# A change to a kernel

A Trainium2 kernel in Tile. Each change is traced through the code before it is run; then its result is given, and at the end why.

## The inputs

From the reference program:

~~~python
D_MODEL = 1024
BATCH = 1
SEQ = 256
DEPTH = 4
DEC_BATCH = 1
DEC_SEQ = 64
PAST_LEN = 256
CHUNK = 64
N_MIXERS = 3
N_RET = (DEPTH + 2) // 3
N_POOL = (DEPTH + 1) // 3
N_ATT = DEPTH // 3
D_FF = 2816
EPS = 1e-6
RET_HEADS = 4
RET_DK = D_MODEL // RET_HEADS
RET_DV = 2 * D_MODEL // RET_HEADS
ROPE_BASE = 10000.0
POOL_WINDOWS = (2, 4, 8, 16)
POOL_GROUPS = 4
POOL_GC = D_MODEL // POOL_GROUPS
POOL_BUF = 15
ATT_HEADS = 16
ATT_HD = D_MODEL // ATT_HEADS
LEFT_CHUNKS = 8
BAND_ROWS = LEFT_CHUNKS * CHUNK
REL_MIN = -(CHUNK - 1)
REL_MAX = 256
REL_SIZE = REL_MAX - REL_MIN + 1
NEG_INF = -1e30
kernel_name = 'hybrid_streaming_encoder_step'
F32 = jnp.float32
_drawn_inputs = setup_inputs
def setup_inputs(seed: int = 0) -> dict:
    key = jax.random.key(seed)
    ks = jax.random.split(key, 26)
    def nrm(k, shape, scale):
        return jax.random.normal(k, shape, F32) * scale
    wc = min(BAND_ROWS, PAST_LEN)
    d = D_MODEL
    return {
        'x_prompt': nrm(ks[0], (BATCH, SEQ, d), 1.0),
        'x_sample': nrm(ks[1], (DEC_BATCH, DEC_SEQ, d), 1.0),
        'c_prompt': nrm(ks[2], (BATCH, d), 1.0),
        'c_sample': nrm(ks[3], (DEC_BATCH, d), 1.0),
        'state_ret': nrm(ks[4], (N_RET, DEC_BATCH, RET_HEADS, RET_DK, RET_DV), 0.5),
        'state_pool': nrm(ks[5], (N_POOL, DEC_BATCH, POOL_BUF, d), 1.0),
        'cache_att_k': nrm(ks[6], (N_ATT, DEC_BATCH, wc, ATT_HEADS, ATT_HD), 1.0),
        'cache_att_v': nrm(ks[7], (N_ATT, DEC_BATCH, wc, ATT_HEADS, ATT_HD), 1.0),
        'norm_g': 1.0 + nrm(ks[8], (DEPTH, 3, d), 0.02),
        'ada_w': nrm(ks[9], (DEPTH, d, 9 * d), 0.5 * d ** -0.5),
        'ada_b': nrm(ks[10], (DEPTH, 9 * d), 0.02),
        'ffn1_w_in': nrm(ks[11], (DEPTH, d, 2 * D_FF), d ** -0.5),
        'ffn1_w_out': nrm(ks[12], (DEPTH, D_FF, d), D_FF ** -0.5),
        'ffn2_w_in': nrm(ks[13], (DEPTH, d, 2 * D_FF), d ** -0.5),
        'ffn2_w_out': nrm(ks[14], (DEPTH, D_FF, d), D_FF ** -0.5),
        'ret_w_in': nrm(ks[15], (N_RET, d, 6 * d), d ** -0.5),
        'ret_w_out': nrm(ks[16], (N_RET, 2 * d, d), (2 * d) ** -0.5),
        'ret_gn_g': 1.0 + nrm(ks[17], (N_RET, RET_HEADS, RET_DV), 0.02),
        'pool_w': nrm(ks[18], (N_POOL, POOL_GROUPS, POOL_GC, POOL_GC), POOL_GC ** -0.5),
        'pool_b': nrm(ks[19], (N_POOL, d), 0.02),
        'pool_scale': 1.0 + nrm(ks[20], (N_POOL, d), 0.02),
        'att_w_qkv': nrm(ks[21], (N_ATT, d, 3 * d), d ** -0.5),
        'att_w_o': nrm(ks[22], (N_ATT, d, d), d ** -0.5),
        'att_q_g': 1.0 + nrm(ks[23], (N_ATT, ATT_HD), 0.02),
        'att_k_g': 1.0 + nrm(ks[24], (N_ATT, ATT_HD), 0.02),
        'att_rel_bias': nrm(ks[25], (N_ATT, ATT_HEADS, REL_SIZE), 0.5),
    }
def setup_inputs(seed=0):
    import zlib
    import numpy as np
    out = dict(_drawn_inputs(seed))
    spreads = {}
    factors = {'cache_att_k': 2.8, 'ret_gn_g': 8.0, 'pool_b': 4.746, 'pool_scale': 8.0, 'att_q_g': 8.0}
    for name, (base, spread) in spreads.items():
        noise = np.random.default_rng([zlib.crc32(name.encode()), seed]).standard_normal(out[name].shape)
        drawn = base * np.exp(spread * noise) if base else spread * noise
        out[name] = __import__('jax').numpy.asarray(drawn.astype(out[name].dtype))
    for name, factor in factors.items():
        out[name] = (out[name] * factor).astype(out[name].dtype)
    return out
~~~

## The kernel

This version passes the check below. Parts that the changes do not touch are left out, as marked.

~~~python
import heapq
from collections import deque
from contextlib import ExitStack
import numpy as np
import concourse.bass as bass
import concourse.tile as tile
from concourse import mybir
from concourse._compat import with_exitstack
F32 = mybir.dt.float32
F32R = mybir.dt.float32r
I32 = mybir.dt.int32
AF = mybir.ActivationFunctionType
ALU = mybir.AluOpType
AX = mybir.AxisListType
PSUM = bass.MemoryType.PSUM
P = 128
D = 1024
KT = D // P
NP_, NS = 256, 64
NT = NP_ + NS
SEQS = ((0, NP_), (NP_, NT))
TOKT = ((0, 128), (128, 256), (256, 320))
NB = NT + 2
# ... lines 24 to 28 left out
RH, RDK, RDV = 4, 256, 512
WINDOWS = (2, 4, 8, 16)
NBUF = 15
NPAIR = 8
HD = 64
REL_MIN, REL_MAX = -63, 256
NEG = -1e30
GAMMA = [1.0 - 2.0 ** (-5.0 - h) for h in range(RH)]
# ... lines 37 to 46 stand in the diff
def sub_tiles(kind, layer):
    j = layer // 3
    out = []
    if kind in ("ffn1", "ffn2"):
        wi, wo = kind + "_w_in", kind + "_w_out"
        for m in range(FT):
# ... lines 53 to 56 left out
            for kt in range(FT):
                out.append((wo, layer, kt, m * P))
    elif kind == "ret":
        for h in range(RH):
            for base, n, w in ((0, 2, RDK), (D, 2, RDK), (2 * D, 4, RDV), (4 * D, 4, RDV)):
# ... lines 62 to 68 stand in the diff
                for m in range(2):
                    out.append(("pool_w", (j, g), kt, m * P))
    else:
        for hp, part in att_columns():
# ... lines 73 to 89 stand in the diff
        starts.append(n)
        n += len(sub_tiles(kind, layer)) // 8
    return starts, n
def ada_plan(subs):
    starts, total = chunk_starts(subs)
    due, room = {}, [0.0] * total
    for n, (kind, layer) in enumerate(subs):
        w_in = {"ffn1": 44, "ffn2": 44, "ret": 48, "att": 24, "pool": 0}[kind]
        due[3 * n + 2] = starts[n] + w_in
        if n + 1 < len(subs):
# ... lines 100 to 102 left out
        for c in range(size):
            if 3 <= c < size - 2:
                room[starts[n] + c] = (ROOM_IN if c < w_in else ROOM_OUT)[kind[:3]]
# ... lines 106 to 117 left out
    at = 1.0
    for i, v in enumerate(on_pe):
        rest = min((due[u] - 2 - at) / (KT / PE_STEP * (k + 1)) for k, u in enumerate(on_pe[i:]))
        for kt in range(0, KT, PE_STEP):
            plan.setdefault(int(at), []).append(("a", v, kt))
            at += max(0.0, rest)
    return plan
def ada_layout(subs):
    return {v: what for todo in ada_plan(subs).values() for what, v, _ in todo} | {0: "a", 1: "a"}
class Consts:
    def __init__(self):
        self.at, self.parts, self.n = {}, [], 0
    def add(self, name, a):
        a = np.asarray(a, np.float32).reshape(P, -1)
        self.at[name] = (self.n, self.n + a.shape[1])
        self.parts.append(a)
        self.n += a.shape[1]
def constants():
# ... lines 136 to 142 left out
    own = (np.arange(P) >= NP_ - NPOOL + P) & (np.arange(P) < NT - NPOOL + P)
# ... lines 144 to 146 left out
def tables():
    c = Consts()
    half = RDK // 2
    inv = np.float32(10000.0) ** (-np.arange(half, dtype=np.float32) / np.float32(half))
    ang = np.arange(NT, dtype=np.float32)[None, :] * inv.astype(np.float32)[:, None]
# ... lines 152 to 161 left out
    c.add("qdec", np.broadcast_to(g ** (np.arange(NS) + 1.0)[None, None, :], (P, RH, NS)))
    return c
def windows():
    out = np.zeros((P, 4, 448))
    for g, w in enumerate(WINDOWS):
# ... lines 167 to 171 left out
        for i in range(NS):
# ... lines 173 to 176 left out
            out[first + NT + 1, g, c] = min(i + 1, w) / w - 1.0
    return out.astype(np.float32)
CONSTS, TABLES = constants(), tables()
class Stream:
    def __init__(self, k, subs):
        self.k, self.nc = k, k.nc
        self.plan = ada_plan(subs)
        _, self.total = chunk_starts(subs)
        self.units = [("a", 1, kt) for kt in range(KT)]
        self.units += [("a", 0, kt) for kt in range(6)] + [("m", 0)] + [("a", 0, kt) for kt in range(6, 8)]
        self.units += [("m", c) for c in range(1, min(AHEAD, self.total))]
        for n in range(self.total):
            todo = self.plan.get(n, [])
            if n + AHEAD < self.total:
                self.units.append(("m", n + AHEAD))
            self.units += [("a", v, i + kt) for what, v, i in todo if what == "a" for kt in range(PE_STEP)]
# ... lines 193 to 196 left out
        self.chunk, self.pos = -1, 8
        for _ in range(NRAW):
            self.load()
    def load(self):
        if self.next_load >= len(self.units):
            return
        u = self.units[self.next_load]
        self.next_load += 1
        t = self.k.raw.tile([P, 1024], F32, tag="raw", name="raw")
        src = self.k.wmain[u[1]] if u[0] == "m" else self.k.wada[u[1], u[2]]
        self.nc.sync.dma_start(out=t, in_=src)
        self.loaded.append((u, t))
# ... lines 209 to 218 left out
    def split_lo(self, c):
        if c < self.total:
            hi, t = self.split_t[c]
            lo = self.k.split.tile([P, 1024], F32R, tag="lo", name="lo")
            self.nc.vector.tensor_tensor(out=lo, in0=t, in1=hi.bitcast(F32), op=ALU.subtract)
            self.load()
            self.split_t[c][1] = lo
    def next_tile(self):
        return self.next_tiles(1)
    def next_tiles(self, n):
        if self.pos == 8:
            self.split_t.pop(self.chunk, None)
            self.chunk += 1
            self.pos = 0
            self.split_hi(self.chunk + AHEAD)
            self.k.tick()
            for what, v, i in self.plan.get(self.chunk, []):
# ... lines 236 to 243 stand in the diff
        hi, lo = self.split_t[self.chunk]
        s = slice(self.pos * P, (self.pos + n) * P)
        self.pos += n
        return hi[:, s], lo[:, s]
class Kernel:
    def __init__(self, ctx, tc, a, subs):
        self.tc, self.nc, self.a = tc, tc.nc, a
        self.subs = subs
# ... lines 252 to 258 stand in the diff
        self.mod = ctx.enter_context(tc.tile_pool(name="mod", bufs=4))
        self.small = ctx.enter_context(tc.tile_pool(name="small", bufs=2))
        self.twin = ctx.enter_context(tc.tile_pool(name="twin", bufs=NTWIN))
        self.wide = ctx.enter_context(tc.tile_pool(name="wide", bufs=NWIDE))
        self.mm = ctx.enter_context(tc.tile_pool(name="mm", bufs=2, space=PSUM))
        self.wk = ctx.enter_context(tc.tile_pool(name="wk", bufs=3, space=PSUM))
        self.adap = ctx.enter_context(tc.tile_pool(name="adap", bufs=1, space=PSUM))
        def load(name, shape):
            t = one.tile(shape, F32, tag=name, name=name)
            self.nc.sync.dma_start(out=t, in_=a[name])
            return t
        nc = self.nc
        self.ct = load("ct", [P, KT, 2])
        self.x = load("xt", [P, KT, NT])
        self.norm_g = load("norm_gt", [P, 3 * DEPTH, KT, 1])
        self.ada_b = load("ada_bt", [P, 9 * DEPTH, KT, 1])
        cst = load("cst", [P, CONSTS.n])
        self.ident, self.blk, self.ones = cst[:, 0:P], cst[:, P:P + 2], cst[:, P + 2:P + 3]
        self.own, self.rest = cst[:, P + 3:P + 4], cst[:, P + 4:P + 5]
        def load_late():
            tab = load("tab", [P, TABLES.n])
            self.vecs = load("vecs", [P, 52])
            def const(name, *dims):
                lo, hi = TABLES.at[name]
                ap = tab[:, lo:hi]
                return ap.rearrange("p (a b) -> p a b", b=dims[1]) if dims else ap
            self.cos, self.sin = const("cos"), const("sin")
            self.dec, self.kdec = const("dec", RH, 256), const("kdec", RH, 3)
            self.qdec = const("qdec", RH, NS)
        self.load_late = load_late
        self.cb = one.tile([P, 2, D], F32, tag="cb", name="cb")
        self.junk = one.tile([P, D], F32, tag="junk", name="junk")
        self.xh = one.tile([P, KT, NPOOL], F32R, tag="xh", name="xh")
        self.xl = one.tile([P, KT, NPOOL], F32R, tag="xl", name="xl")
        self.rx = one.tile([P, NPOOL], F32, tag="rx", name="rx")
        self.acc = one.tile([P, 384], F32, tag="acc", name="acc")
        self.cpad = one.tile([P, KT, 32], F32, tag="cpad", name="cpad")
        nc.vector.memset(self.rx, 1.0)
        nc.vector.memset(self.acc, 0.0)
        nc.vector.memset(self.cpad, 0.0)
        self.modv = {}
        self.ada_ps = None
    def mm3(self, out, hi, lo, xh, xl, start, stop):
        t = self.nc.tensor
        t.matmul(out=out, lhsT=hi, rhs=xh, start=start, stop=False)
# ... lines 304 to 318 stand in the diff
        return self.wide.tile([P, NT], F32, tag="wide", name=name)
    def parts(self, src):
        t = self.twins("part", F32R)
        hi, lo = t[:, 0, 0:NT], t[:, 1, 0:NT]
        self.nc.scalar.activation(out=hi, in_=src, func=AF.Copy)
        self.nc.vector.tensor_tensor(out=lo, in0=src, in1=hi.bitcast(F32), op=ALU.subtract)
        return hi, lo
    def parts_later(self, src, done):
        t = self.twins("part", F32R)
        hi, lo = t[:, 0, 0:NT], t[:, 1, 0:NT]
# ... lines 329 to 332 left out
        self.at(1, rest)
# ... lines 334 to 346 left out
    def at(self, delay, f):
        self.queued += 1
        heapq.heappush(self.queue, (self.now + delay, self.queued, f))
    def after_norm(self, delay, f):
        self.at(max(delay, self.rx_at - self.now), f)
    def tick(self):
        self.now += 1
        while self.queue and self.queue[0][0] <= self.now:
# ... lines 355 to 358 left out
    def ada_pe(self, v, kts):
        nc = self.nc
        for kt in kts:
            if kt == 0:
                self.ada_ps = self.adap.tile([P, 256], F32, tag="ada", name="ada")
            t = self.stream.take(("a", v, kt))
# ... lines 365 to 367 left out
            self.stream.load()
        if kts[-1] == KT - 1:
            tr = self.small.tile([P, KT, 32], F32, tag="adat", name="adat", bufs=1)
# ... lines 371 to 373 left out
    def ada_dve(self, v, i):
# ... lines 375 to 377 left out
        t = self.stream.take(("d", v, i))
        for s in range(2):
            nc.vector.scalar_tensor_tensor(out=self.junk, in0=t, scalar=1.0, in1=self.cb[:, s], op0=ALU.mult,
                                           op1=ALU.mult, accum_out=self.modv[v][:, i, s:s + 1])
        self.stream.load()
        if i == KT - 1:
            self.ada_end(v, self.modv[v], self.modv[v])
    def ada_end(self, v, o, src):
# ... lines 386 to 389 left out
        kind = self.subs[n][0]
# ... lines 391 to 396 left out
    def operand_hi(self, n, t):
        g = self.modv[3 * n + 1]
        for s, (b, e) in enumerate(SEQS):
            self.nc.scalar.activation(out=self.xh[:, t, b:e], in_=self.x[:, t, b:e], func=AF.Copy,
                                      scale=g[:, t, s:s + 1])
    def operand_lo(self, n, t):
        g = self.modv[3 * n + 1]
        for s, (b, e) in enumerate(SEQS):
# ... lines 405 to 407 left out
    def square(self, t):
        sq = self.acc if t == 0 else self.single("sq")
        self.nc.scalar.activation(out=sq[:, 0:NT], in_=self.x[:, t, :], func=AF.Square)
        return sq
    def add_square(self, t, sq):
        if t:
            self.nc.vector.tensor_tensor(out=self.acc[:, 0:NT], in0=self.acc[:, 0:NT], in1=sq[:, 0:NT], op=ALU.add)
    def shift_columns(self, n):
        nc = self.nc
        b = self.modv[3 * n]
        nc.scalar.activation(out=self.xh[:, :, NT:NB], in_=b, func=AF.Copy)
        nc.vector.tensor_tensor(out=self.xl[:, :, NT:NB], in0=b, in1=self.xh[:, :, NT:NB].bitcast(F32), op=ALU.subtract)
    def rstd(self, cols):
        ps = self.wk.tile([P, 512], F32, tag="wk", name="stat")
        for k, (b, e) in enumerate(cols):
            self.nc.tensor.matmul(out=ps[:, k:k + 1], lhsT=self.acc[:, b:e], rhs=self.ones, start=True, stop=True)
        m = self.small.tile([P, 3], F32, tag="m3", name="m3")
        self.nc.vector.tensor_scalar(out=m, in0=ps[:, 0:3], scalar1=1.0 / D, scalar2=EPS, op0=ALU.mult, op1=ALU.add)
        return self.rsqrt(m, 3)
    def begin(self):
        nc = self.nc
        st = {}
        def stat():
            st["y"] = self.rstd(tuple((P * k, P * k + P) for k in range(3)))
        def spread():
            y = st["y"]
            ps = self.wk.tile([P, 512], F32, tag="wk", name="rps")
            for k, (b, e) in enumerate(TOKT):
                nc.tensor.matmul(out=ps[:, b:e], lhsT=y[:, k:k + 1].to_broadcast([P, P]), rhs=self.ident[:, 0:e - b],
                                 start=True, stop=True)
            nc.vector.tensor_copy(out=self.rx[:, 0:NT], in_=ps[:, 0:NT])
        self.at(5, stat)
        self.at(8, spread)
        self.rx_at = self.now + 8
    def residual(self, n, m, ps, gain=None):
        nc = self.nc
        self.finish_operand()
        g = self.modv[3 * n + 2] if gain is None else gain
        for s, (b, e) in enumerate(SEQS):
            nc.vector.scalar_tensor_tensor(out=self.x[:, m, b:e], in0=ps[:, b:e], scalar=g[:, m, s:s + 1],
                                           in1=self.x[:, m, b:e], op0=ALU.mult, op1=ALU.add)
        self.after_residual(n, m)
    def after_residual(self, n, m):
        if n + 1 == len(self.subs):
# ... lines 452 to 458 left out
        self.unfinished = rest
        if m == KT - 1:
            self.finish_operand()
        else:
            self.at(1, self.finish_operand)
    def finish_operand(self):
        f, self.unfinished = self.unfinished, None
        if f is not None:
            f()
    def project(self, ps, ncol=NB):
        for kt in range(KT):
            hi, lo = self.stream.next_tile()
# ... lines 471 to 477 left out
    def shifted(self, t, func=AF.Identity):
        for s, (b, e) in enumerate(SEQS):
            self.nc.scalar.activation(out=t[:, b:e], in_=t[:, b:e], func=func, bias=t[:, NT + s:NT + s + 1])
        return t
    def ffn(self, n):
        nc = self.nc
        hid = []
        def evac(ps):
# ... lines 486 to 492 stand in the diff
        self.begin()
        for m in range(FT):
            ps = self.banks()
            for kt in range(KT):
                for i in range(2):
                    hi, lo = self.stream.next_tile()
                    self.mm3(ps[:, i, 0:NB], hi, lo, self.xh[:, kt, 0:NB], self.xl[:, kt, 0:NB], kt == 0, kt == KT - 1)
            self.after_norm(1, lambda ps=ps: evac(ps))
        for m in range(KT):
            po = self.bank()
            for kt in range(FT):
                hi, lo = self.stream.next_tile()
                if m == 0 and kt == 0:
                    if n + 1 < len(self.subs):
# ... lines 507 to 510 left out
                self.mm3(po[:, 0:NT], hi, lo, h, l, kt == 0, kt == FT - 1)
            self.residual(n, m, po)
    def retention(self, n, layer):
        nc, a, j = self.nc, self.a, layer // 3
        with self.tc.tile_pool(name=f"ret{n}", bufs=2) as rp:
            y1 = [None] * (4 * RH)
# ... lines 517 to 523 stand in the diff
        vt = rp.tile([P, 3, RDV], F32, tag="vt", name="vt", bufs=1)
        kd = rp.tile([P, 3, RDK], F32, tag="kd", name="kd", bufs=1)
        sd = rp.tile([P, 448], F32, tag="sd", name="sd", bufs=1)
        qd = rp.tile([P, 2, NS], F32, tag="qd", name="qd", bufs=1)
        mv = self.small.tile([P, 3, 2], F32, tag="mv", name="mv")
        def wk():
            return self.wk.tile([P, 512], F32, tag="wk", name="wk")
        def linear(ps, dst):
            dst += [self.shifted(t) for t in self.normed(ps)]
        def gated(ps):
            g.extend(self.shifted(t, AF.Silu) for t in self.normed(ps))
        def rotate(z):
            z0, z1 = (t[:, 0:NT] for t in z)
            r = self.twins("rot")
            r0, r1 = r[:, 0, 0:NT], r[:, 1, 0:NT]
# ... lines 539 to 548 left out
        def k_rows(ts):
            ps = wk()
            for i, t in enumerate(ts):
                b, e = TOKT[t]
                for d in range(2):
                    nc.tensor.transpose(out=ps[0:e - b, 256 * i + P * d:256 * i + P * d + P], in_=k[d][:, b:e],
                                        identity=self.ident)
            for i, t in enumerate(ts):
                for b, e, o in halves(t):
                    nc.scalar.activation(out=kd[o:o + e, t, :], in_=ps[b:e, 256 * i:256 * i + 256], func=AF.Copy,
                                         scale=self.kdec[b:e, h, t:t + 1])
        def v_rows(t):
            b, e = TOKT[t]
            ps = wk()
            for i in range(4):
                nc.tensor.transpose(out=ps[0:e - b, P * i:P * i + P], in_=v[i][:, b:e], identity=self.ident)
            for b, e, o in halves(t):
                nc.scalar.activation(out=vt[o:o + e, t, :], in_=ps[b:e, :], func=AF.Copy)
        def scores():
            ps = wk()
# ... lines 569 to 576 left out
            for d in range(2):
                nc.vector.tensor_tensor(out=qd[:, d], in0=q[d][:, NP_:NT], in1=self.qdec[:, h, :], op=ALU.mult)
        def attend(t):
            if t == 0:
                nc.vector.memset(mv, 1.0)
            r = TOKT[t][1] - TOKT[t][0]
            ps = wk()
            pairs = (((sd[:, 0:128], vt[:, 0]),), ((sd[:, 128:256], vt[:, 0]), (sd[:, 256:384], vt[:, 1])),
                     ((qd[:, 0], s0[:, 0]), (qd[:, 1], s0[:, 1]), (sd[0:NS, 384:448], vt[0:NS, 2])))[t]
            for i, (w, x) in enumerate(pairs):
                nc.tensor.matmul(out=ps[0:r, :], lhsT=w, rhs=x, start=i == 0, stop=i == len(pairs) - 1)
            o.append(ps)
            st = self.small.tile([P, 6], F32, tag="bn", name="bn")
            nc.vector.bn_stats(out=st[0:r], in_=ps[0:r, :])
            nc.vector.bn_aggr(out=mv[0:r, t, :], in_=st[0:r])
        def group_norm():
# ... lines 593 to 597 left out
            for t, (b, e) in enumerate(TOKT):
                r = e - b
                u = rp.tile([P, RDV], F32, tag="on", name="on", bufs=3)
# ... lines 601 to 603 left out
        def gate(i):
            ps = wk()
            for t, (b, e) in enumerate(TOKT):
                nc.tensor.transpose(out=ps[:, b:e], in_=on[t][0:e - b, P * i:P * i + P],
                                    identity=self.ident[0:e - b, 0:e - b])
            c = 16 * j + 4 * h + i
            y = self.single("y")
            nc.vector.scalar_tensor_tensor(out=y, in0=ps[:, 0:NT], scalar=self.vecs[:, c:c + 1], in1=g[i][:, 0:NT],
                                           op0=ALU.mult, op1=ALU.mult)
            y1[4 * h + i] = self.parts(y)
        def state_prompt(d):
            ps = wk()
            for t in range(2):
                nc.tensor.matmul(out=ps, lhsT=kd[:, t, P * d:P * d + P], rhs=vt[:, t], start=t == 0, stop=t == 1)
            st = rp.tile([P, RDV], F32, tag="st", name="st", bufs=3)
            nc.scalar.activation(out=st, in_=ps, func=AF.Copy)
            nc.gpsimd.dma_start(out=a["ret_p"][j, h, d], in_=st)
        def state_sample():
            ps = [wk(), wk()]
# ... lines 623 to 625 left out
            for d in range(2):
                st = rp.tile([P, RDV], F32, tag="st", name="st", bufs=3)
                nc.vector.scalar_tensor_tensor(out=st, in0=s0[:, d], scalar=float(GAMMA[h] ** 64), in1=ps[d],
                                               op0=ALU.mult, op1=ALU.add)
                nc.gpsimd.dma_start(out=a["ret_s"][j, h, d], in_=st)
        def columns(f):
            ps = self.banks()
            for i in range(2):
                self.project(ps[:, i])
            self.after_norm(1, lambda: f(ps))
        s0 = None
        def load_state():
            nonlocal s0
            s0 = rp.tile([P, 2, RDV], F32, tag="s0", name="s0", bufs=1)
            nc.gpsimd.dma_start(out=s0, in_=a["s0"][j, h])
        self.at(12, load_state)
        for z in (q, k):
            columns(lambda ps, z=z: linear(ps, z))
            self.after_norm(1, lambda z=z: rotate(z))
        self.at(7, lambda: k_rows((0, 1)))
        self.at(8, scores)
        self.at(9, lambda: k_rows((2,)))
        for _ in range(2):
            columns(lambda ps: linear(ps, v))
        for t in range(3):
            self.at(4 + t, lambda t=t: v_rows(t))
            self.at(7 + t, lambda t=t: attend(t))
        self.at(9, group_norm)
        last = h == RH - 1
        for i in range(4):
            self.at(13 + (1 if last else 2) * i, lambda i=i: gate(i))
        for d in range(2):
            self.at(18 + d if last else 14 + 2 * d, lambda d=d: state_prompt(d))
        self.at(20, state_sample)
# ... lines 660 to 673 stand in the diff
            if kt == nk - 1:
                self.residual(n, m, ps[m])
    def pooling(self, n, layer):
        nc, a = self.nc, self.a
        v = nc.vector
        cols = ((0, P), (P, 2 * P), (NPOOL - P, NPOOL))
        with self.tc.tile_pool(name=f"pool{n}", bufs=1) as pp:
            def one(name, shape):
                return pp.tile(shape, F32, tag=name, name=name)
            g, b = self.modv[3 * n + 1], self.modv[3 * n]
            win = one("win", [P, 4, 448])
            nc.gpsimd.dma_start(out=win, in_=a["win"])
            buf = one("buf", [P, KT, 16])
# ... lines 687 to 690 left out
            gain, add = one("gain", [P, KT, 2]), one("add", [P, KT, 2])
            rows = one("rows", [P, KT, 2, NBUF])
            for s, (_, e) in enumerate(SEQS):
                v.tensor_tensor(out=gain[:, :, s], in0=self.modv[3 * n + 2][:, :, s], in1=self.vecs[:, 40:48],
                                op=ALU.mult)
# ... lines 696 to 705 stand in the diff
                        c = 4 * q + 2 * i + kt
                        for t, (c0, c1) in enumerate(cols):
                            self.mm3(ps[t, q][:, 256 * i:256 * i + 256], self.xh[:, c, c0:c1], self.xl[:, c, c0:c1],
                                     hi, lo, kt == 0, kt == 1)
                if q == 0:
# ... lines 711 to 713 left out
                    for m in range(KT):
                        for s, (c0, c1) in enumerate(SEQS):
                            nc.gpsimd.tensor_scalar(out=self.x[:, m, c0:c1], in0=self.x[:, m, c0:c1],
                                                    scalar1=add[:, m, s:s + 1], scalar2=None, op0=ALU.add)
            if n + 1 < len(self.subs):
                self.shift_columns(n + 1)
            for t in range(3):
                nc.scalar.activation(out=u[t][:, 0:512], in_=ps[t, 0], func=AF.Copy, scale=y[:, t:t + 1])
# ... lines 722 to 728 stand in the diff
                self.residual(n, m, po, gain)
            rp = self.wk.tile([P, 512], F32, tag="wk", name="rps")
            for t, (c0, c1) in enumerate(TOKT):
                o = c0 - cols[t][0]
                nc.tensor.matmul(out=rp[:, c0:c1], lhsT=y[:, t:t + 1].to_broadcast([P, P]),
                                 rhs=self.ident[:, o:o + c1 - c0], start=True, stop=True)
            full = [P, KT, NBUF]
            for s, (_, e) in enumerate(SEQS):
                r = rows[:, :, s]
                v.tensor_tensor(out=r, in0=r, in1=rp[:, None, e - NBUF:e].to_broadcast(full), op=ALU.mult)
                v.tensor_tensor(out=r, in0=r, in1=g[:, :, s:s + 1].to_broadcast(full), op=ALU.mult)
                v.tensor_tensor(out=r, in0=r, in1=b[:, :, s:s + 1].to_broadcast(full), op=ALU.add)
            nc.gpsimd.dma_start(out=a["pool_o"], in_=rows)
    def attention(self, n, layer):
# ... lines 743 to 753 stand in the diff
        fb, fs, ck, cv, vt, pr, pt = (None,) * 7
        z = {}
        def start():
            nonlocal fb, fs, ck, cv, vt, pr, pt
            fb = ap.tile([P, 2, 384], F32, tag="fb", name="fb")
            nc.gpsimd.dma_start(out=fb, in_=a["fb"][:, hp])
            nc.gpsimd.memset(fb[0:64, :, 320:384], NEG)
            fs = ap.tile([P, NT], F32, tag="fs", name="fs")
            nc.gpsimd.dma_start(out=fs, in_=a["fs"][:, hp])
            ck = ap.tile([P, NP_], F32, tag="ck", name="ck")
            nc.gpsimd.dma_start(out=ck, in_=a["ckt"][:, hp])
            vt = ap.tile([P, 3, P], F32, tag="vt", name="vt")
            pr = ap.tile([P, 1088], F32, tag="pr", name="pr")
            pt = [ap.tile([P, 384], F32, tag=f"pt{e}", name="pt", bufs=1) for e in range(3)]
        def old_values():
            nonlocal cv
            cv = ap.tile([P, 2, P], F32, tag="cv", name="cv")
            nc.gpsimd.dma_start(out=cv, in_=a["cv"][:, :, P * hp:P * hp + P])
        def wk():
            return self.wk.tile([P, 512], F32, tag="wk", name="wk")
        def linear(ps, names):
            sq = self.twins("sq") if names == "qk" else None
            for i, (t, name) in enumerate(zip(self.normed(ps), names)):
                z[name] = self.shifted(t)[:, 0:NT]
                if name == "v":
                    nc.gpsimd.dma_start(out=a["v_o"][hp], in_=z[name])
                else:
                    z[name + "2"] = sq[:, i]
                    nc.scalar.activation(out=z[name + "2"][:, 0:NT], in_=z[name], func=AF.Square)
        def stats():
            ps = wk()
            for i, s in enumerate(("q2", "k2")):
                for t, (b, e) in enumerate(TOKT):
# ... lines 787 to 793 left out
            rq = z["rq"] = self.small.tile([P, 6], F32, tag="rq", name="rq")
            ts(out=rq, in0=y[:, 0:6], scalar1=HD ** -0.5, scalar2=None, op0=ALU.mult)
        def v_rows():
            ps = wk()
            for t, (b, e) in enumerate(TOKT):
                nc.tensor.transpose(out=ps[0:e - b, P * t:P * t + P], in_=z["v"][:, b:e], identity=self.ident)
            nc.scalar.activation(out=vt[:, 0:2].rearrange("p a b -> p (a b)"), in_=ps[:, 0:256], func=AF.Copy)
            nc.scalar.activation(out=vt[0:NS, 2], in_=ps[0:NS, 256:384], func=AF.Copy)
        def keys():
            ps = wk()
            for t, (b, e) in enumerate(TOKT):
                r = e - b
                w = z["y"][0:r, 6 + 2 * t:8 + 2 * t]
                for i in range(2):
                    nc.tensor.matmul(out=ps[64 * i:64 * i + 64, b:e], lhsT=w[:, i:i + 1].to_broadcast([r, 64]),
                                     rhs=self.ident[0:r, 0:r], start=True, stop=True)
            t = self.twins("keys")
            kn, kq = t[:, 0, 0:NT], t[:, 1, 0:NT]
            nc.vector.scalar_tensor_tensor(out=kn, in0=z["k"], scalar=self.vecs[:, 49:50], in1=ps[:, 0:NT],
                                           op0=ALU.mult, op1=ALU.mult)
            ts(out=kq, in0=kn, scalar1=self.vecs[:, 48:49], scalar2=None, op0=ALU.mult)
            nc.gpsimd.dma_start(out=a["k_o"][hp], in_=kn)
            z["kq"] = kq
            ts(out=ck, in0=ck, scalar1=self.vecs[:, 48:49], scalar2=None, op0=ALU.mult)
        def softmax(parts):
# ... lines 819 to 821 left out
            for i, p in enumerate(parts):
# ... lines 823 to 825 left out
            for i, p in enumerate(parts):
# ... lines 827 to 829 left out
        def prompt_scores():
            q, k = z["q"], z["kq"]
            parts = []
            for e in range(2):
                ps = wk()
# ... lines 835 to 837 left out
                for t, (b, f) in enumerate(((0, 128), (128, 384))):
                    p = pr[:, 384 * e + b:384 * e + f]
# ... lines 840 to 842 left out
        def sample_scores():
            ps = wk()
# ... lines 845 to 849 left out
            p = pr[:, 768:1088]
            for e in range(2):
                r = slice(64 * e, 64 * e + 64)
                scored(p[r], ps[r, 0:NT], z["rq"][r, 4 + e:5 + e], fs[r])
            softmax([p])
        def turn(e):
            ps = wk()
            src = [pr[:, c:min(c + P, 1088)] for c in range(384 * e, min(384 * e + 384, 1088), P)]
            for i, p in enumerate(src):
                r = p.shape[1]
                nc.tensor.transpose(out=ps[0:r, P * i:P * i + P], in_=p, identity=self.ident)
            if e < 2:
                nc.scalar.activation(out=pt[e], in_=ps[:, 0:384], func=AF.Copy)
            else:
                nc.scalar.activation(out=pt[e][:, 0:256], in_=ps[:, 0:256], func=AF.Copy)
                nc.scalar.activation(out=pt[e][0:NS, 256:384], in_=ps[0:NS, 256:384], func=AF.Copy)
        def values():
            ps = wk()
            for e in range(2):
                r = slice(64 * e, 64 * e + 64)
                s = pt[2].rearrange("p (t x) -> p t x", t=3)[:, :, 64 * e:64 * e + 64]
                for out, pairs in ((ps[r, 0:128], ((vt[:, 0, r], pt[e][:, 0:128]),)),
                                   (ps[r, 128:256], ((vt[:, 0, r], pt[e][:, 128:256]), (vt[:, 1, r], pt[e][:, 256:384]))),
                                   (ps[r, 256:320], ((cv[:, 0, r], s[:, 0]), (cv[:, 1, r], s[:, 1]),
                                                     (vt[0:NS, 2, r], s[0:NS, 2])))):
                    for i, (w, x) in enumerate(pairs):
                        nc.tensor.matmul(out=out, lhsT=w, rhs=x, start=i == 0, stop=i == len(pairs) - 1)
            o1[hp] = self.parts(ps[:, 0:NT])
        def columns(names):
            ps = self.banks()[:, 0:len(names)]
            for i in range(len(names)):
                self.project(ps[:, i])
            self.after_norm(1, lambda: linear(ps, names))
# ... lines 883 to 894 stand in the diff
    nc = k.nc
    k.stream = Stream(k, subs)
    nc.scalar.activation(out=k.cpad[:, :, 0:2], in_=k.ct, func=AF.Silu)
    for t in range(KT):
        k.add_square(t, k.square(t))
    k.ada_pe(1, range(KT))
    for t in range(KT):
        k.operand_hi(0, t)
        k.operand_lo(0, t)
    k.ada_pe(0, range(0, 6))
    k.stream.split_hi(0)
    k.stream.split_lo(0)
    k.ada_pe(0, range(6, 8))
    k.shift_columns(0)
    for c in range(1, AHEAD):
        k.stream.split_hi(c)
        k.stream.split_lo(c)
    k.load_late()
    nc.gpsimd.dma_start(out=k.cb, in_=a["cb"])
    nc.scalar.activation(out=k.cb, in_=k.cb, func=AF.Silu)
    for n, (kind, layer) in enumerate(subs):
        if kind in ("ffn1", "ffn2"):
            k.ffn(n)
        elif kind == "ret":
            k.retention(n, layer)
        elif kind == "pool":
            k.pooling(n, layer)
        else:
            k.attention(n, layer)
@with_exitstack
def kernel_body(ctx, tc, a, subs=SUBS):
    with tc.manual_schedule():
        build(ctx, tc, a, subs)
def feature_major(v, n):
    return np.ascontiguousarray(np.asarray(v).reshape(n, KT, P).transpose(2, 0, 1))
def lay_out(inputs, subs=SUBS):
    i = {k: np.asarray(v) for k, v in inputs.items()}
    f = np.float32
    tiles = [t for kind, layer in subs for t in sub_tiles(kind, layer)]
    wmain = np.empty((len(tiles) // 8, P, 8, P), f)
    for n, (w, j, kt, col) in enumerate(tiles):
        wmain[n // 8, :, n % 8] = i[w][j][kt * P:(kt + 1) * P, col:col + P]
    wmain = wmain.reshape(-1, P, 1024)
    nv = 3 * len(subs)
    wada = np.empty((nv, KT, P, 1024), f)
    layout = ada_layout(subs)
    for v in range(nv):
        w = i["ada_w"][v // 9][:, (v % 9) * D:(v % 9 + 1) * D]
        if layout[v] == "a":
            wada[v] = w.reshape(KT, P, KT, 4, 32).transpose(0, 1, 3, 2, 4).reshape(KT, P, 1024)
        else:
            wada[v] = w.reshape(D, KT, P).transpose(1, 2, 0)
# ... lines 947 to 951 left out
    fs = fb[0:NS, :, 0:NT].reshape(NS, NPAIR, 2, NT)
    qg, kg = i["att_q_g"][0], i["att_k_g"][0]
    vecs = np.concatenate([
        feature_major(i["ret_gn_g"].reshape(4, D), 4).reshape(P, 32),
# ... lines 956 to 959 left out
    return {
        "wmain": wmain, "wada": wada,
        "xt": x.reshape(NT, KT, P).transpose(2, 1, 0),
        "ct": c.reshape(2, KT, P).transpose(2, 1, 0),
        "cb": np.broadcast_to(c[None], (P, 2, D)),
        "norm_gt": feature_major(i["norm_g"].reshape(3 * DEPTH, D), 3 * DEPTH)[..., None],
        "ada_bt": feature_major(i["ada_b"].reshape(9 * DEPTH, D), 9 * DEPTH)[..., None],
# ... lines 967 to 969 left out
        "s0": i["state_ret"][:, 0].reshape(2, RH, 2, P, RDV).transpose(0, 1, 3, 2, 4),
        "win": windows(),
        "buf": np.concatenate([i["state_pool"][0, 0], np.zeros((1, D), f)]).reshape(16, KT, P).transpose(2, 1, 0),
        "ckt": i["cache_att_k"][0, 0].reshape(NP_, NPAIR, P).transpose(2, 1, 0),
        "cv": i["cache_att_v"][0, 0].reshape(2, P, D).transpose(1, 0, 2),
        "fb": fb.reshape(P, NPAIR, 2, 384),
        "fs": fs.transpose(2, 0, 1, 3).reshape(P, NPAIR, NT),
    }
OUTS = {
    "yt": (P, KT, NT),
    "ret_p": (2, RH, 2, P, RDV),
    "ret_s": (2, RH, 2, P, RDV),
    "pool_o": (P, KT, 2, NBUF),
    "k_o": (NPAIR, P, NT),
    "v_o": (NPAIR, P, NT),
}
def kernel(**inputs):
# ... lines 987 to 1000 left out
    y = got["yt"].transpose(2, 1, 0).reshape(NT, D)
    ko = got["k_o"].transpose(2, 0, 1).reshape(NT, 16, HD)
    vo = got["v_o"].transpose(2, 0, 1).reshape(NT, 16, HD)
    pool = got["pool_o"].transpose(2, 3, 1, 0).reshape(2, NBUF, D)
    c = np.ascontiguousarray
    return (c(y[None, :NP_]), c(y[None, NP_:]),
            got["ret_p"].reshape(2, 1, RH, RDK, RDV), got["ret_s"].reshape(2, 1, RH, RDK, RDV),
            c(pool[None, 0:1]), c(pool[None, 1:2]),
            c(ko[None, None, :NP_]), c(vo[None, None, :NP_]), c(ko[None, None, NP_:]), c(vo[None, None, NP_:]))
~~~

## The check

Each version is built for the chip and then run in the instruction-level simulator with its race detector on. The run must end, and the outputs must be finite and agree with the reference within bounds. A version can fail by a data race, a semaphore race, a deadlock, NaN or inf, wrong values, a read of memory that it has not written, or a refusal by the build. The simulator fills memory that was never written with NaN and refuses most reads of bytes that still belong to an earlier tile. Tile gives a tile its slot at its first write; tiles of one tag take their slots in the order in which the code first writes them, while other ready work may be reordered; a deadlock over slots is found when the kernel is built. The race detector takes semaphore waits and drains, with what follows from them, as order. Queue order serves between TensorE's matmuls and transposes, except in the row-tile case below; on another engine it does not order a compute instruction's write after an earlier compute instruction's read, whatever the distance. It also counts as data races, when nothing orders them, two engines on one PSUM bank and 32-partition quadrant, reads included; two matmuls from different row tiles of one tiling mode into one bank and quadrant; and two Pool instructions in which different Q7 cores both read or both write the same 16 partitions, the cores being counted from each operand's start partition. A wait on an engine's compute instruction covers its earlier compute instructions. Most reads of SBUF or PSUM bytes last written under another tensor's name are refused, padding included.

## Change 1, to the kernel above

~~~diff
--- before.py
+++ after.py
@@ -37,10 +37,16 @@
 SUBS = []
 for _i in range(DEPTH):
     SUBS += [("ffn1", _i), (("ret", "pool", "att")[_i % 3], _i), ("ffn2", _i)]
-PE_STEP=1
-ROOM_IN = {"ffn": 0.4, "ret": 0.1, "poo": 0.0, "att": 0.0}
-ROOM_OUT = {"ffn": 0.6, "ret": 0.4, "poo": 0.0, "att": 0.3}
+PE_STEP = 1
+ROOM_IN = {"ffn": 0.4, "ret": 0.2, "poo": 0.0, "att": 0.0}
+ROOM_OUT = {"ffn": 0.6, "ret": 0.5, "poo": 0.0, "att": 0.3}
 AHEAD = 3
+ATT_EARLY = (4,)
+RET_EARLY = (12,)
+ATT_DELAYS = (3, 6, 8, 10, 12, 13, 13, 15)
+ATT_GAP = 3
+ATT_LATE = 3
+V_DELAY = 5
 NRAW = 6
 NTWIN, NWIDE = 24, 2
 NSPLIT = AHEAD + 1
@@ -62,7 +68,7 @@
                 for m in range(n):
                     for kt in range(KT):
                         out.append(("ret_w_in", j, kt, base + h * w + m * P))
-        out += [("ret_w_out", j, kt, m * P) for m, kt in out_order(4 * RH, 12)]
+        out += [("ret_w_out", j, kt, m * P) for m, kt in out_order(4 * RH, RET_EARLY)]
     elif kind == "pool":
         for g in range(4):
             for kt in range(2):
@@ -73,17 +79,17 @@
             for base in ((0, D), (2 * D,))[part]:
                 for kt in range(KT):
                     out.append(("att_w_qkv", j, kt, base + hp * P))
-        out += [("att_w_o", j, kt, m * P) for m, kt in out_order(NPAIR, 6)]
+        out += [("att_w_o", j, kt, m * P) for m, kt in out_order(NPAIR, ATT_EARLY)]
     return out
 def out_order(nk, early):
-    out = [(m, kt) for kts in (range(early), range(early, nk)) for m in range(4) for kt in kts]
+    cuts = (0, *early, nk)
+    out = [(m, kt) for a, b in zip(cuts, cuts[1:]) for m in range(4) for kt in range(a, b)]
     return out + [(m, kt) for m in range(4, KT) for kt in range(nk)]
 def att_columns():
-    late = (NPAIR - 3, NPAIR - 2, NPAIR - 1)
     out = [(0, 0), (1, 0), (0, 1), (1, 1)]
     for hp in range(2, NPAIR):
-        out += [(hp, 0)] if hp in late else [(hp, 0), (hp, 1)]
-    return out + [(hp, 1) for hp in late]
+        out += [(hp, 0)] if hp >= ATT_LATE else [(hp, 0), (hp, 1)]
+    return out + [(hp, 1) for hp in range(ATT_LATE, NPAIR)]
 def chunk_starts(subs):
     starts, n = [], 0
     for kind, layer in subs:
@@ -236,8 +242,8 @@
                 if what == "a":
                     self.k.ada_pe(v, range(i, i + PE_STEP))
         elif self.pos == 4:
+            self.split_lo(self.chunk + AHEAD)
             self.k.tick()
-            self.split_lo(self.chunk + AHEAD)
             for what, v, i in self.plan.get(self.chunk, []):
                 if what == "d":
                     self.k.ada_dve(v, i)
@@ -252,7 +258,7 @@
         self.wmain, self.wada = a["wmain"], a["wada"]
         self.now, self.queued, self.queue = 0, 0, []
         self.rx_at = 0
-        self.unfinished, self.half = None, None
+        self.unfinished = None
         one = self.one = ctx.enter_context(tc.tile_pool(name="one", bufs=1))
         self.raw = ctx.enter_context(tc.tile_pool(name="raw", bufs=NRAW))
         self.split = ctx.enter_context(tc.tile_pool(name="split", bufs=NSPLIT))
@@ -304,15 +310,12 @@
         t.matmul(out=out, lhsT=hi, rhs=xl, start=False, stop=False)
         t.matmul(out=out, lhsT=lo, rhs=xh, start=False, stop=stop)
     def banks(self):
-        self.half = None
         return self.mm.tile([P, 2, 512], F32, tag="mm", name="mm")
     def bank(self):
-        if self.half is None:
-            t = self.banks()
-            self.half = t[:, 1]
-            return t[:, 0]
-        t, self.half = self.half, None
-        return t
+        return self.banks()[:, 0]
+    def four_banks(self):
+        t = (self.banks(), self.banks())
+        return [t[i % 2][:, i // 2] for i in range(4)]
     def twins(self, name, dt=F32, n=2):
         return self.twin.tile([P, n, NB], dt, tag="twin", name=name)
     def single(self, name):
@@ -486,7 +489,7 @@
             g, u = self.normed(ps)
             self.shifted(g, AF.Silu)
             self.shifted(u)
-            self.at(1, lambda: combine(g[:, 0:NT], u[:, 0:NT]))
+            self.at(2, lambda: combine(g[:, 0:NT], u[:, 0:NT]))
         def combine(g, u):
             nc.vector.tensor_tensor(out=u, in0=u, in1=g, op=ALU.mult)
             self.parts_later(u, hid.append)
@@ -517,7 +520,7 @@
             self.begin()
             for h in range(RH):
                 self.retention_head(rp, j, h, y1)
-            self.out_projection(n, 4 * RH, 12, y1)
+            self.out_projection(n, 4 * RH, RET_EARLY, y1)
     def retention_head(self, rp, j, h, y1):
         nc, a = self.nc, self.a
         q, k, v, g, o, on = [], [], [], [], [], []
@@ -660,14 +663,14 @@
         for _ in range(2):
             columns(gated)
     def out_projection(self, n, nk, early, operands):
-        ps = {}
+        ps = dict(enumerate(self.four_banks()))
         for i, (m, kt) in enumerate(out_order(nk, early)):
             hi, lo = self.stream.next_tile()
             if i == 0 and n + 1 < len(self.subs):
                 self.shift_columns(n + 1)
             if operands[kt] is None:
                 self.flush()
-            if kt == 0:
+            if kt == 0 and m >= 4:
                 ps[m] = self.bank()
             h, l = operands[kt]
             self.mm3(ps[m][:, 0:NT], hi, lo, h, l, kt == 0, kt == nk - 1)
@@ -696,10 +699,11 @@
                 v.tensor_tensor(out=add[:, :, s], in0=gain[:, :, s], in1=self.vecs[:, 32:40], op=ALU.mult)
                 nc.scalar.activation(out=rows[:, :, s], in_=self.x[:, :, e - NBUF:e], func=AF.Copy)
             u = [one(f"u{t}", [P, D]) for t in range(3)]
-            ps = {}
+            four = self.four_banks()
+            ps = {(t, 0): four[t] for t in range(3)} | {(0, 1): four[3]}
             for q in range(2):
-                for t in range(3):
-                    ps[t, q] = (self.wk.tile([P, 512], F32, tag="wk", name="pm") if q == 1 and t else self.bank())
+                if q == 1:
+                    ps |= {(t, 1): self.wk.tile([P, 512], F32, tag="wk", name="pm") for t in (1, 2)}
                 for i in range(2):
                     for kt in range(2):
                         hi, lo = self.stream.next_tiles(2)
@@ -722,7 +726,7 @@
             for t in range(3):
                 v.tensor_scalar(out=u[t][:, 512:D], in0=ps[t, 1], scalar1=y[:, t:t + 1], scalar2=None, op0=ALU.mult)
             for m in range(KT):
-                po = self.bank()
+                po = self.wk.tile([P, 512], F32, tag="wk", name="pw") if m % 2 else self.bank()
                 for t, (w0, w1, b0, b1) in enumerate(((0, 256, 0, 256), (256, 384, 128, 256), (384, 448, 256, 320))):
                     nc.tensor.matmul(out=po[:, b0:b1], lhsT=u[t][:, P * m:P * m + P], rhs=win[:, m // 2, w0:w1],
                                      start=t != 1, stop=t != 0)
@@ -743,11 +747,12 @@
         nc, a = self.nc, self.a
         with self.tc.tile_pool(name=f"att{n}", bufs=2) as ap:
             o1 = [None] * NPAIR
+            self.chain = 0
             self.begin()
             pairs = [self.attention_pair(ap, hp, o1) for hp in range(NPAIR)]
             for hp, part in att_columns():
                 pairs[hp][part]()
-            self.out_projection(n, NPAIR, 6, o1)
+            self.out_projection(n, NPAIR, ATT_EARLY, o1)
     def attention_pair(self, ap, hp, o1):
         nc, a = self.nc, self.a
         ts = nc.vector.tensor_scalar
@@ -883,12 +888,14 @@
         def first():
             start()
             columns("qk")
-            for delay, f in ((4, stats), (7, keys), (9, prompt_scores), (10, sample_scores), (11, old_values), (13, lambda: turn(0)),
-                             (14, lambda: turn(1)), (15, lambda: turn(2)), (17, values)):
-                self.at(delay, f)
+            self.chain = max(self.now, self.rx_at - 1, self.chain + ATT_GAP)
+            steps = (stats, keys, prompt_scores, sample_scores, lambda: turn(0), lambda: turn(1), lambda: turn(2), values)
+            self.at(self.chain - self.now + 6, old_values)
+            for delay, f in zip(ATT_DELAYS, steps):
+                self.at(self.chain - self.now + delay, f)
         def second():
             columns("v")
-            self.at(5, v_rows)
+            self.at(V_DELAY, v_rows)
         return first, second
 def build(ctx, tc, a, subs=SUBS):
     k = Kernel(ctx, tc, a, subs)
~~~

### Trace

1. The diff, hunk by hunk.
- Constants: ROOM_IN/ROOM_OUT for "ret" rise. New RET_EARLY=(12,), ATT_EARLY=(4,), ATT_DELAYS, ATT_GAP=3, ATT_LATE=3, V_DELAY=5.
- `sub_tiles`, `out_order`, `att_columns`: weight order. The attention output cut moves from 6 to 4, and the postponed v columns go from pairs 5..7 to `hp >= 3`.
- `next_tiles`: `split_lo` moves before `tick` at pos 4.
- `bank`, `banks`, `four_banks`: tag "mm", 2 slots of 2 banks; the half bookkeeping goes.
- `ffn`: `combine` is queued 2 ticks after evacuation (was 1).
- `out_projection`: four banks taken first.
- `pooling`: accumulators in four mm banks plus two "wk" tiles; odd output blocks go to "wk".
- `attention`, `first`, `second`: a `chain` clock places the queued steps.

2. Weight order. `lay_out` and the kernel both use `out_order` and `att_columns`. With cuts (0,4,8), m=0..3 take kt 0..3, then m=0..3 take kt 4..7, then m=4..7 take kt 0..7: 16+16+32=64 tiles. With cuts (0,12,16), the order equals the old one. Columns: 8 pairs × 3 × 8 = 192 tiles = 24 chunks, matching `w_in` 24 for att. Host and device agree.

3. Does the ada plan outrun its rows? The room values alter positions. The deciding lines of `ada_plan` are partly left out, so nothing is concluded from them.

4. `split_lo` before `tick`. It reads the raw tile of chunk+3 and writes "lo", which is first read three chunks later. `self.load()` now comes before the queued functions. `units` still orders the loads, and the raw tile has had its high part taken at pos 8. Nothing in this printed order is reversed.

5. PSUM in `out_projection`. `four_banks` gives m0=A[0], m1=B[0], m2=A[1], m3=B[1]. A is first written at i=0, B at i=4 or i=12. Does the last column tile still hold a slot? Its evacuation is queued at now+1, and the `next_tile` of i=0 ticks at pos 8 before the matmul, so it is traced first. m=4 takes A's slot after the residuals of m0 and m2, m=5 takes B's after m1 and m3, all traced before. The four accumulating groups lie in four different banks, so no `start` clears another group's bits, given the zero region of one bank that the Trainium skill's PSUM page states.

6. `ffn`. Each m takes 16 tiles, 2 chunks, 4 ticks. Evacuation falls at +1, `combine` at +3, the rest of `parts_later` at +4; the next evacuation is at +5. Twin slots: 22 hidden parts plus one g/u tile = 23 of 24. For m=21 the last part is ready about tile 12 of the output phase, and is used at tile 21. The first norm: begin at 0, m0 ends at 4, its evacuation at 8, m2's first write after tick 9 reuses its slot. This holds.

7. `pooling`. (0,0)=A[0], (1,0)=B[0], (2,0)=A[1], (0,1)=B[1]; (1,1) and (2,1) are two of three wk slots. All six are copied into u before the m loop. Even m needs an mm slot, odd m a wk slot; both are free by then, and each po is read by `residual` in the same trip. ScalarE and VectorE read PSUM and write SBUF, both legal. Pool's `tensor_scalar` touches only x and `add`, both in SBUF. The banks total 4+3+1=8, as before.

8. The attention clock. `next_tiles` ticks at pos 8 and at pos 4, so 8 tiles make 2 ticks: "qk" is 16 tiles = 4 ticks, "v" is 2 ticks. Take `begin` as 0, so `rx_at`=8.
- Pair 0 first: ends at 4, chain=max(4,7,...)=7; stats 10, keys 13, scores 15 and 17, turns 19,20,20, values 22.
- Pair 1 first: ends at 8, chain=max(8,7,10)=10; values 25.
- Pair 0 second: ends at 10, `v_rows` 15. Pair 1 second: ends at 12, `v_rows` 17. Both precede their values.
- Pair 2: first ends at 16, values 31; second ends at 18, `v_rows` 23. In order.

9. Middle trip, pair 3. `(hp, 0)` alone is emitted since 3 >= ATT_LATE. Its first ends at 22, chain=max(22,7,19)=22, values at 22+15=37. The firsts of pairs 4, 5, 6, 7 end at 26, 30, 34, 38. Only then does second(3) run, ending at 40, with `self.at(V_DELAY, v_rows)` at 45. Question: is anything else writing pair 3's vt before tick 37? `start` only does `vt = ap.tile([P, 3, P], ...)`. The writers are the two activations in `v_rows`: `out=vt[:, 0:2]...` and `out=vt[0:NS, 2]`. `values` reads `vt[:, 0, r]` as lhsT with no guard. `at` pushes by time and `tick` pops what is due, so `values` of pair 3 is traced 8 ticks before its vt is written.

10. Does any later mechanism hold it back? The `self.flush()` in `out_projection` runs only afterwards. `chain` gives a minimum only from now, rx and gap, never from v. The other late pairs: pair 4 values 41 against v_rows 47; pair 5 45 against 49; pair 6 49 against 51; pair 7 53 against 53, where the lower `queued` number, that of `values`, pops first. All five are reversed. The old order had pair 5: first ends 34, values 51, second ends 44, v_rows 49; so the old code wrote first.

11. What does the read meet? Tile derives dependencies from traced accesses: a read with no earlier write has no producer to wait on, and the later write becomes a write after read. The vt tag has 2 slots, previously holding pairs 1 and 2, so the bytes would be another tile's old data, or a tile with no slot yet. Either is a read of unwritten memory. A cycle is not needed for this.

12. Other attention buffers: `cv` is loaded at chain+6 and read at +15. `pt` has bufs=1: turns of pair 0 at 19 and 20, values 22, and pair 1's turn(0) also at 22. Pair 0's `values` was pushed earlier, hence traced first. The tightest later gap is 4 ticks, also in order.

13. Weighing. The PSUM, twin and weight-order changes close. Certain on every schedule is the read of pair 3's vt before its `v_rows`, first met in the attention layer. The forecast is a refused read of unwritten or foreign tile bytes; a refusal at build or a slot deadlock over the same tile is the lesser alternative.

Verdict before the run: it reads memory that it has not written, or goes out of bounds (chance of passing: 4 in 100).

### Result

The version read memory that it had not written, or went out of bounds.

~~~text
RuntimeError: Attempt to read data for sbuf tensor vt_16581 (id: 2021) accessed memory that's potentially conflicting with
  - vt_16117 (line 770, id: 1951)
~~~

## Trying a fix

Steps 9 and 10 found it: `values` reads `vt_16581` before its `v_rows`, in bytes last written as `vt_16117`, from line 770. `ATT_LATE = 3` sets it off. A repair must trace `v_rows` first; with 5, pair 5 still ties at tick 49, so 6 is needed.

~~~diff
--- before.py
+++ after.py
@@ -46,5 +46,5 @@
 ATT_DELAYS = (3, 6, 8, 10, 12, 13, 13, 15)
 ATT_GAP = 3
-ATT_LATE = 3
+ATT_LATE = 6
 V_DELAY = 5
 NRAW = 6
~~~

With 6, `v_rows` falls at 15, 17, 23, 29, 35, 41, 51, 53 and `values` at 22, 25, 31, 37, 43, 49, 55, 59. Every write comes first, and each `vt` write follows the `values` of two pairs before. Host and kernel share `att_columns`. Pair 6 is unfinished when the projection wants it at tick 53, so `flush` runs, likely in order. What remains is a fault hidden later in attention or in left-out lines. Chance of passing: 85 in 100.

The patched version passed the check.

The run confirms that the order by tick now holds; the patched version was not run on a chip. The patch cures the fault by a constant. "so 6 is needed" holds only as the least value when `ATT_LATE` alone is changed: with `ATT_LATE = 5`, `V_DELAY = 4` puts pair 5's `v_rows` at 48, before 49 (not run). It gives up part of the change: two pairs stay late instead of five, fewer than the three of the original. `V_DELAY` and `ATT_DELAYS` remain unguarded places to mend. The behaviour of `flush` rested on left-out lines.

## Why change 1 failed

The deciding rule comes from the check and the message: most reads of bytes still belonging to an earlier tile are refused, the read of `vt` in `values` among them. The original was protected by `(17, values)` and by postponing only pairs 5 to 7: pair 5's `v_rows` at 49, `values` at 51.

The code settles the chip: `values` is issued on TensorE with no wait on its own V rows, so the attention sum would use stale bytes. That is harm (not run).

The trace in hindsight. Steps 9 and 10 decided it, and the recount of the late pairs agrees with them.

Step 12 is false in "The tightest later gap is 4 ticks". Later chains are at least 4 apart, but `values` at chain+15 against the next `turn(0)` at chain+12 leaves 1 tick, for example 37 and 38. The order still holds.

The result settles step 11's alternatives: the read met another "vt" tile's bytes, and the build gave a program. Step 3 drew nothing from the left-out lines. Step 6 relies on the partly left-out body of `parts_later`. The patched version showed no second fault. In it the projection calls `flush` at tick 53, so the times 55 and 59 for the last two `values` are queue times, which `flush` likely brings forward.

To carry over. When a change postpones the producer of a tile or shortens a fixed delay of its consumer, compute both queue times for every pair, ties included, and look for a guard that ties the read to the write.
